# A change to a kernel

A Trainium2 kernel in Tile. Each change is traced through the code before it is run; then its result is given, and at the end why.

## The inputs

From the reference program:

~~~python
D_MODEL = 1024
BATCH = 1
SEQ = 512
DEPTH = 1
D_MIX = D_MODEL
D_RNN = D_MIX // 2
RNN_BLOCKS = 8
RNN_BW = D_RNN // RNN_BLOCKS
CONV_W = 4
RG_C = 8.0
D_ATT = D_MIX - D_RNN
HEAD_DIM = 64
N_HEADS = D_ATT // HEAD_DIM
Q_BLOCK = 128
D_FF = 2816
N_IN = 2 * D_RNN + 3 * D_ATT
EPS = 1e-6
kernel_name = "hybrid_rglru_stickbreaking_macaron"
_drawn_inputs = setup_inputs
def setup_inputs(seed: int = 0) -> dict:
    key = jax.random.key(seed)
    ks = jax.random.split(key, 24)
    f32 = jnp.float32
    def nrm(k, shape, scale):
        return jax.random.normal(k, shape, f32) * scale
    def gain(k, n):
        return 1.0 + 0.02 * jax.random.normal(k, (DEPTH, n), f32)
    a_base = jax.random.uniform(ks[13], (DEPTH, D_RNN), f32, 0.9, 0.999)
    s = a_base ** (1.0 / RG_C)
    rg_lambda = jnp.log(s) - jnp.log1p(-s)
    return {
        "x": nrm(ks[0], (BATCH, SEQ, D_MODEL), 1.0),
        "ffn1_norm": gain(ks[1], D_MODEL),
        "ffn1_w_gate": nrm(ks[2], (DEPTH, D_MODEL, D_FF), D_MODEL ** -0.5),
        "ffn1_w_up": nrm(ks[3], (DEPTH, D_MODEL, D_FF), D_MODEL ** -0.5),
        "ffn1_w_down": nrm(ks[4], (DEPTH, D_FF, D_MODEL), D_FF ** -0.5),
        "mix_norm": gain(ks[5], D_MODEL),
        "w_in": nrm(ks[6], (DEPTH, D_MODEL, N_IN), D_MODEL ** -0.5),
        "conv_w": nrm(ks[7], (DEPTH, CONV_W, D_RNN), CONV_W ** -0.5),
        "conv_b": nrm(ks[8], (DEPTH, D_RNN), 0.01),
        "rg_w_a": nrm(ks[9], (DEPTH, RNN_BLOCKS, RNN_BW, RNN_BW), RNN_BW ** -0.5),
        "rg_b_a": nrm(ks[10], (DEPTH, D_RNN), 0.01),
        "rg_w_x": nrm(ks[11], (DEPTH, RNN_BLOCKS, RNN_BW, RNN_BW), RNN_BW ** -0.5),
        "rg_b_x": nrm(ks[12], (DEPTH, D_RNN), 0.01),
        "rg_lambda": rg_lambda,
        "q_norm": gain(ks[14], HEAD_DIM),
        "k_norm": gain(ks[15], HEAD_DIM),
        "rnn_out_norm": gain(ks[16], D_RNN),
        "attn_out_norm": gain(ks[17], D_ATT),
        "w_out": nrm(ks[18], (DEPTH, D_MIX, D_MODEL), D_MIX ** -0.5),
        "ffn2_norm": gain(ks[19], D_MODEL),
        "ffn2_w_gate": nrm(ks[20], (DEPTH, D_MODEL, D_FF), D_MODEL ** -0.5),
        "ffn2_w_up": nrm(ks[21], (DEPTH, D_MODEL, D_FF), D_MODEL ** -0.5),
        "ffn2_w_down": nrm(ks[22], (DEPTH, D_FF, D_MODEL), D_FF ** -0.5),
    }
def setup_inputs(seed=0):
    import zlib
    import numpy as np
    out = dict(_drawn_inputs(seed))
    spreads = {}
    factors = {'ffn1_norm': 5.355,
     'mix_norm': 2.892,
     'rg_b_a': 64.0,
     'rg_b_x': 64.0,
     'q_norm': 8.0,
     'k_norm': 8.0,
     'rnn_out_norm': 133.124,
     'attn_out_norm': 137.052,
     'ffn2_norm': 30.559,
     'conv_b': 6.765}
    for name, (base, spread) in spreads.items():
        noise = np.random.default_rng([zlib.crc32(name.encode()), seed]).standard_normal(out[name].shape)
        drawn = base * np.exp(spread * noise) if base else spread * noise
        out[name] = __import__('jax').numpy.asarray(drawn.astype(out[name].dtype))
    for name, factor in factors.items():
        out[name] = (out[name] * factor).astype(out[name].dtype)
    return out
~~~

## The kernel

This version passes the check below.

~~~python
from contextlib import ExitStack, nullcontext
import concourse.bass as bass
import concourse.tile as tile
from concourse import mybir
from concourse.masks import make_identity
from concourse._compat import with_exitstack
F32 = mybir.dt.float32
F32R = mybir.dt.float32r
BF16 = mybir.dt.bfloat16
AF = mybir.ActivationFunctionType
ALU = mybir.AluOpType
PSUM = bass.MemoryType.PSUM
P = 128
T = 512
D = 1024
KD = D // P
DFF = 2816
NF = DFF // P
DR = 512
NJ = DR // P
NB = T // P
HD = 64
NH = 8
EPS = 1e-6
RG_C = 8.0
CHUNKS = [8, 7, 7]
WARM = 9
WEIGH = (1, 4, 5, 7, 9, 10, 13, 15, 16, 19)
FILL = (4, 8, 12, 16)
REST = (18, 23, 23)
C_G1, C_GM, C_G2 = 0, 8, 16
C_CW, C_CB, C_BA, C_BX, C_LAM = 24, 40, 44, 48, 52
C_RN, C_AN, C_QN, C_KN = 56, 60, 64, 65
NVEC = 66
@with_exitstack
def hybrid_layer_kernel(
    ctx: ExitStack,
    tc: tile.TileContext,
    xT: bass.AP,
    vecs: bass.AP,
    wg1: bass.AP,
    wu1: bass.AP,
    wd1: bass.AP,
    w_rg: bass.AP,
    w_qkv: bass.AP,
    bd_a: bass.AP,
    bd_x: bass.AP,
    w_out: bass.AP,
    wg2: bass.AP,
    wu2: bass.AP,
    wd2: bass.AP,
    out: bass.AP,
):
    nc = tc.nc
    const = ctx.enter_context(tc.tile_pool(name="const", bufs=1))
    wpool = ctx.enter_context(tc.tile_pool(name="wpool", bufs=3))
    xpool = ctx.enter_context(tc.tile_pool(name="xpool", bufs=1))
    stat = ctx.enter_context(tc.tile_pool(name="stat", bufs=2))
    banks = {}
    def psum(name, **tags):
        if banks:
            banks.pop("stack").close()
        banks["stack"] = ExitStack()
        banks["pool"] = banks["stack"].enter_context(
            tc.tile_pool(name=f"ps_{name}", bufs=1, space=PSUM, reuse_waits="tile")
        )
        banks["tags"] = tags
    def f32(ap):
        return ap.bitcast(F32)
    def bank(name, tag="b"):
        return banks["pool"].tile([P, T], F32, tag=tag, name=name, bufs=banks["tags"][tag])
    mhalf = const.tile([P, 8], F32, tag="mhalf", name="mhalf")
    nc.vector.memset(mhalf, -0.5)
    warm = const.tile([P, 8], F32, tag="warm", name="warm")
    nc.scalar.activation(warm, mhalf, AF.Sigmoid)
    vec = const.tile([P, NVEC], F32, tag="vec", name="vec")
    nc.sync.dma_start(vec, vecs)
    zero = const.tile([P, 1], F32, tag="zero", name="zero")
    nc.vector.memset(zero, 0.0)
    ones = const.tile([P, P], F32, tag="ones", name="ones")
    nc.vector.memset(ones, 1.0)
    ident = const.tile([P, P], F32, tag="ident", name="ident")
    make_identity(nc, ident)
    fut = const.tile([P, P], F32, tag="fut", name="fut")
    nc.vector.memset(fut, 0.0)
    nc.gpsimd.affine_select(
        out=fut, in_=fut, pattern=[[-1, P]], compare_op=ALU.is_gt, fill=-1e30, base=0, channel_multiplier=1
    )
    ident_b = const.tile([P, P], BF16, tag="ident_b", name="ident_b")
    nc.vector.tensor_copy(ident_b, ident)
    fut_b = const.tile([P, P], BF16, tag="fut_b", name="fut_b")
    nc.vector.tensor_copy(fut_b, fut)
    x = [xpool.tile([P, T], F32, tag=f"x{k}", name=f"x{k}") for k in range(KD)]
    def weights(src, name, n=KD * P):
        raw = wpool.tile([P, n], F32, tag="wr", name=f"r_{name}")
        nc.sync.dma_start(raw, src)
        hi = wpool.tile([P, n], F32R, tag="wh", name=f"h_{name}")
        nc.scalar.copy(hi, raw)
        lo = wpool.tile([P, n], F32R, tag="wl", name=f"l_{name}")
        nc.vector.tensor_sub(lo, raw, f32(hi))
        return hi, lo
    def weights_early(*args):
        with tc.high_priority(offset=200):
            return weights(*args)
    def mm3(out_, wh, wl, ah, al, start, stop):
        nc.tensor.matmul(out_, wh, ah, start=start, stop=False)
        nc.tensor.matmul(out_, wh, al, start=False, stop=False)
        nc.tensor.matmul(out_, wl, ah, start=False, stop=stop)
    class Normed:
        def __init__(self, name):
            self.name = name
            self.h, self.l = [], []
            self.acc = None
        def add(self, xk, gain, j):
            n = self.name
            h = xpool.tile([P, T], F32R, tag="xh", name=f"xh_{n}{j}", bufs=8)
            nc.scalar.activation(h, xk, AF.Copy, scale=gain)
            l = xpool.tile([P, T], F32R, tag="xl", name=f"xl_{n}{j}", bufs=8)
            nc.vector.scalar_tensor_tensor(
                l, xk, gain, f32(h), op0=ALU.mult, op1=ALU.subtract
            )
            self.h.append(h)
            self.l.append(l)
        def square(self, xk, j):
            n = self.name
            if self.acc is None:
                self.acc = stat.tile([P, T], F32, tag="sqa", name=f"sqa_{n}", bufs=1)
                nc.scalar.activation(self.acc, xk, AF.Square)
            else:
                sq = stat.tile([P, T], F32, tag="sq", name=f"sq_{n}{j}")
                nc.scalar.activation(sq, xk, AF.Square)
                nc.gpsimd.tensor_add(self.acc, self.acc, sq)
        def rsqrt(self, dim):
            n = self.name
            pt = bank(f"pst_{n}", "y")
            for b in range(NB):
                self.summed = nc.tensor.matmul(
                    pt[:, b : b + 1],
                    self.acc[:, b * P : (b + 1) * P],
                    ones[:, 0:1],
                    start=True,
                    stop=True,
                )
            m = stat.tile([P, NB], F32, tag="m", name=f"m_{n}")
            nc.vector.tensor_scalar(
                m, pt[:, 0:NB], 1.0 / dim, EPS, op0=ALU.mult, op1=ALU.add
            )
            r = stat.tile([P, NB], F32, tag="r", name=f"r_{n}")
            nc.gpsimd.tensor_tensor(r, m, mhalf[:, 0:NB], op=ALU.pow)
            self.r = r
        def spread(self):
            n, r = self.name, self.r
            pt = bank(f"psr_{n}", "y")
            for b in range(NB):
                self.spreading = nc.tensor.transpose(
                    pt[:, b * P : (b + 1) * P], r[:, b : b + 1].to_broadcast([P, P]), ident
                )
            rb = stat.tile([P, T], F32, tag="rb", name=f"rb_{n}", bufs=1)
            nc.scalar.copy(rb, pt)
            self.rb = rb
    def ffn(name, xn, wg, wu, wd, first, done):
        with tc.tile_pool(name=f"ffn_{name}", bufs=2, reuse_waits="tile") as fp:
            def products(f, between=None):
                n = f"{name}{f}"
                gh, gl = weights(wg[f], f"g{n}")
                uh, ul = weights(wu[f], f"u{n}")
                pg, pu = bank(f"pg{n}"), bank(f"pu{n}")
                for pt, wh, wl in ((pg, gh, gl), (pu, uh, ul)):
                    for k in range(KD):
                        s = slice(k * P, (k + 1) * P)
                        mm3(pt, wh[:, s], wl[:, s], xn.h[k], xn.l[k], k == 0, k == KD - 1)
                    if between and pt is pg:
                        between()
                return pg, pu
            ahead = first() if first else [products(0)]
            xn.rsqrt(D)
            ahead.append(products(len(ahead), xn.spread))
            rb = xn.rb
            f0 = 0
            for c, nf in enumerate(CHUNKS):
                hh, hl = [], []
                for f in range(f0, f0 + nf):
                    n = f"{name}{f}"
                    pg, pu = ahead[f] if f < len(ahead) else products(f)
                    g = fp.tile([P, T], F32, tag="g", name=f"gg{n}")
                    nc.vector.tensor_mul(g, pg, rb)
                    sg = fp.tile([P, T], F32, tag="sg", name=f"sg{n}")
                    nc.scalar.activation(sg, g, AF.Sigmoid)
                    u = fp.tile([P, T], F32, tag="u", name=f"uu{n}")
                    nc.vector.tensor_mul(u, pu, rb)
                    nc.vector.tensor_mul(u, u, g)
                    h = fp.tile([P, T], F32, tag="h", name=f"hf{n}")
                    nc.vector.tensor_mul(h, u, sg)
                    h_h = fp.tile([P, T], F32R, tag="hh", name=f"hh{n}", bufs=9)
                    nc.scalar.copy(h_h, h)
                    h_l = fp.tile([P, T], F32R, tag="hl", name=f"hl{n}", bufs=9)
                    nc.vector.tensor_sub(h_l, h, f32(h_h))
                    hh.append(h_h)
                    hl.append(h_l)
                last = c == len(CHUNKS) - 1
                for k in range(KD):
                    n = f"{name}{c}_{k}"
                    wh, wl = weights(wd[k, :, f0 * P : (f0 + nf) * P], f"d{n}", nf * P)
                    cuts = (0, T // 2, T) if last and done is None and k == KD - 1 else (0, T)
                    for t0, t1 in zip(cuts, cuts[1:]):
                        t = slice(t0, t1)
                        pt = bank(f"pd{n}_{t0}")
                        for i in range(nf):
                            s = slice(i * P, (i + 1) * P)
                            mm3(pt[:, t], wh[:, s], wl[:, s], hh[i][:, t], hl[i][:, t], i == 0, i == nf - 1)
                        nc.vector.scalar_tensor_tensor(
                            x[k][:, t], pt[:, t], 0.5, x[k][:, t], op0=ALU.mult, op1=ALU.add
                        )
                        if last and done is None:
                            nc.sync.dma_start(out[:, k, t], x[k][:, t])
                    if last and done is not None:
                        done(k)
                f0 += nf
    psum("ffn_a", b=6, y=2)
    pt = bank("warm")
    for _ in range(WARM):
        nc.tensor.matmul(pt[:, :P], ones, ones, start=True, stop=True)
    n1 = Normed("a")
    def first_products():
        with tc.tile_pool(name="first", bufs=1, reuse_waits="tile") as fi:
            ws = [(wg1, 0), (wu1, 0), (wg1, 1), (wu1, 1)]
            raw, hi, lo, pts = [], [], [], []
            last = None
            for i in range(len(ws)):
                raw.append(fi.tile([P, KD * P], F32, tag=f"wr{i}", name=f"first_r{i}"))
                hi.append(fi.tile([P, KD * P], F32R, tag=f"wh{i}", name=f"first_h{i}"))
                lo.append(fi.tile([P, KD * P], F32R, tag=f"wl{i}", name=f"first_l{i}"))
                pts.append(bank(f"first_p{i}"))
            for kk in range(KD // 2):
                s = slice(2 * kk * P, (2 * kk + 2) * P)
                nc.sync.dma_start(x[2 * kk], xT[:, 2 * kk, :])
                for i, (w, f) in enumerate(ws):
                    nc.sync.dma_start(raw[i][:, s], w[f][:, s])
                nc.sync.dma_start(x[2 * kk + 1], xT[:, 2 * kk + 1, :])
            for kk in range(KD // 2):
                s = slice(2 * kk * P, (2 * kk + 2) * P)
                ks = (2 * kk, 2 * kk + 1)
                for k in ks:
                    n1.add(x[k], vec[:, C_G1 + k : C_G1 + k + 1], k)
                    if k == ks[0]:
                        nc.vector.tensor_copy(hi[0][:, s], raw[0][:, s])
                        for i in range(1, len(ws)):
                            copied = nc.scalar.copy(hi[i][:, s], raw[i][:, s])
                            last = copied if kk == 1 else last
                        for i in range(len(ws)):
                            nc.vector.tensor_sub(lo[i][:, s], raw[i][:, s], f32(hi[i][:, s]))
                for k in ks:
                    s = slice(k * P, (k + 1) * P)
                    for wp, xp in ((hi, n1.h), (hi, n1.l), (lo, n1.h)):
                        for i in range(len(ws)):
                            nc.tensor.matmul(
                                pts[i],
                                wp[i][:, s],
                                xp[k],
                                start=k == 0 and wp is hi and xp is n1.h,
                                stop=k == KD - 1 and wp is lo,
                            )
            with tc.issue_after(last.ins):
                for k in range(KD):
                    n1.square(x[k], k)
        return [(pts[0], pts[1]), (pts[2], pts[3])]
    nm = Normed("m")
    def into(norm, c):
        def done(k):
            norm.add(x[k], vec[:, c + k : c + k + 1], k)
            norm.square(x[k], k)
        return done
    ffn("a", n1, wg1, wu1, wd1, first_products, into(nm, C_GM))
    mix = ctx.enter_context(ExitStack())
    mp = mix.enter_context(tc.tile_pool(name="mix", bufs=2, reuse_waits="tile"))
    lam = vec[:, C_LAM : C_LAM + NJ]
    sm = [mp.tile([P, NJ], F32, tag=f"lam{i}", name=f"lam{i}", bufs=1) for i in range(5)]
    nc.scalar.activation(sm[0], lam, AF.Abs)
    nc.scalar.activation(sm[0], sm[0], AF.Sigmoid, scale=-1.0)
    nc.vector.tensor_scalar(sm[1], sm[0], -1.0, 2.0, op0=ALU.mult, op1=ALU.add)
    nc.vector.reciprocal(sm[1], sm[1])
    nc.vector.tensor_mul(sm[1], sm[1], sm[0])
    nc.vector.tensor_mul(sm[2], sm[1], sm[1])
    nc.vector.tensor_scalar(sm[3], sm[2], 1.0 / 17, 1.0 / 15, op0=ALU.mult, op1=ALU.add)
    for d in (13, 11, 9, 7, 5, 3, 1):
        nc.vector.tensor_mul(sm[3], sm[3], sm[2])
        nc.vector.tensor_scalar_add(sm[3], sm[3], 1.0 / d)
    nc.vector.tensor_mul(sm[3], sm[3], sm[1])
    nc.vector.tensor_scalar(sm[4], lam, -1.0, 0.0, op0=ALU.mult, op1=ALU.max)
    nc.vector.scalar_tensor_tensor(sm[4], sm[3], 2.0, sm[4], op0=ALU.mult, op1=ALU.add)
    half_c = mp.tile([P, NJ], F32, tag="half_c", name="half_c", bufs=1)
    nc.vector.tensor_scalar_mul(half_c, sm[4], RG_C / 2)
    neg_c = mp.tile([P, NJ], F32, tag="neg_c", name="neg_c", bufs=1)
    nc.vector.tensor_scalar_mul(neg_c, sm[4], -RG_C)
    gq = mp.tile([P, 1], F32, tag="gq", name="gq", bufs=1)
    nc.vector.tensor_scalar_mul(gq, vec[:, C_QN : C_QN + 1], HD**-0.5)
    gk = vec[:, C_KN : C_KN + 1]
    def blockdiag(src, name):
        raw = wpool.tile([P, NJ * P], F32, tag="wr", name=f"bd{name}")
        nc.sync.dma_start(raw, src)
        hi = rp.tile([P, NJ * P], F32R, tag=f"bdh{name}", name=f"bdh{name}", bufs=1)
        nc.scalar.copy(hi, raw)
        lo = rp.tile([P, NJ * P], F32R, tag=f"bdl{name}", name=f"bdl{name}", bufs=1)
        nc.vector.tensor_sub(lo, raw, f32(hi))
        return hi, lo
    def v1(c):
        return vec[:, c : c + 1]
    rnn = ExitStack()
    rp = rnn.enter_context(tc.tile_pool(name="rnn", bufs=1, reuse_waits="tile"))
    tau = rp.tile([P, NJ, T], F32, tag="tau", name="tau")
    dec = rp.tile([P, NJ, T], F32, tag="dec", name="dec")
    ix, gel, conv = [], [], []
    def project(j, between=None):
        pts = []
        for c, n in ((j, "xr"), (NJ + j, "ga")):
            wh, wl = weights_early(w_rg[c], f"{n}{j}")
            pt = bank(f"p{n}{j}")
            for k in range(KD):
                s = slice(k * P, (k + 1) * P)
                mm3(pt, wh[:, s], wl[:, s], nm.h[k], nm.l[k], k == 0, k == KD - 1)
            pts.append(pt)
            if between and n == "xr":
                between()
        return pts
    def convolve(j, pr, pg):
        xr = rp.tile([P, T + 3], F32, tag="xr", name=f"xr{j}")
        nc.vector.memset(xr[:, 0:3], 0.0)
        nc.vector.tensor_mul(xr[:, 3:], pr, nm.rb)
        g = rp.tile([P, T], F32, tag=f"gel{j}", name=f"gel{j}")
        nc.vector.tensor_mul(g, pg, nm.rb)
        xc = rp.tile([P, T], F32, tag="xc", name=f"xc{j}", bufs=2)
        nc.gpsimd.tensor_scalar(
            xc, xr[:, 3:], v1(C_CW + 3 * NJ + j), v1(C_CB + j), op0=ALU.mult, op1=ALU.add
        )
        for w in range(3):
            nc.vector.scalar_tensor_tensor(
                xc, xr[:, w : w + T], v1(C_CW + w * NJ + j), xc, op0=ALU.mult, op1=ALU.add
            )
        xch = rp.tile([P, T], F32R, tag="xch", name=f"xch{j}", bufs=2)
        nc.scalar.copy(xch, xc)
        xcl = rp.tile([P, T], F32R, tag="xcl", name=f"xcl{j}", bufs=2)
        nc.vector.tensor_sub(xcl, xc, f32(xch))
        conv.append((xc, xch, xcl))
        g2 = rp.tile([P, T], F32, tag="g2", name=f"g2{j}")
        nc.scalar.activation(g2, g, AF.Square)
        k0 = 2.0 * (2.0 / 3.141592653589793) ** 0.5
        nc.gpsimd.tensor_scalar(g2, g2, k0 * 0.044715, k0, op0=ALU.mult, op1=ALU.add)
        nc.gpsimd.tensor_mul(g2, g2, g)
        nc.scalar.activation(g2, g2, AF.Sigmoid)
        nc.gpsimd.tensor_mul(g, g, g2)
        gel.append(g)
    def gate(j):
        xc, xch, xcl = conv[j]
        s = slice(j * P, (j + 1) * P)
        pa = bank(f"pa{j}")
        mm3(pa, bah[:, s], bal[:, s], xch, xcl, True, True)
        px = bank(f"px{j}")
        mm3(px, bxh[:, s], bxl[:, s], xch, xcl, True, True)
        nc.scalar.activation(dec[:, j, :], pa, AF.Sigmoid, bias=v1(C_BA + j))
        nc.scalar.activation(tau[:, j, :], dec[:, j, :], AF.Tanh, scale=half_c[:, j : j + 1])
        i = rp.tile([P, T], F32, tag=f"ix{j}", name=f"ix{j}")
        box["gate"] = nc.scalar.activation(i, px, AF.Sigmoid, bias=v1(C_BX + j))
        nc.gpsimd.tensor_mul(i, i, xc)
        ix.append(i)
    yrh, yrl = [], []
    box = {}
    yn = Normed("r")
    def recur():
        with tc.issue_after(box["gate"].ins):
            for j in range(NJ):
                nc.scalar.activation(dec[:, j, :], dec[:, j, :], AF.Exp, scale=neg_c[:, j : j + 1])
        last = nc.scalar.activation(tau, tau, AF.Sqrt)
        with tc.issue_after(last.ins):
            nc.scalar.activation(warm, mhalf, AF.Sigmoid)
        for j in range(NJ):
            nc.vector.tensor_mul(ix[j], ix[j], tau[:, j, :])
            nc.vector.scalar_tensor_tensor(
                ix[j], dec[:, j, :], 1.0, ix[j], op0=ALU.add, op1=ALU.mult
            )
            nc.vector.tensor_tensor_scan(
                tau[:, j, :], dec[:, j, :], ix[j], 0.0, op0=ALU.mult, op1=ALU.add
            )
            nc.gpsimd.tensor_mul(gel[j], gel[j], tau[:, j, :])
    def rnn_out():
        for j in range(NJ):
            h = xpool.tile([P, T], F32R, tag="xh", name=f"yrh{j}", bufs=8)
            nc.scalar.activation(h, gel[j], AF.Copy, scale=v1(C_RN + j))
            l = xpool.tile([P, T], F32R, tag="xl", name=f"yrl{j}", bufs=8)
            nc.vector.scalar_tensor_tensor(
                l, gel[j], v1(C_RN + j), f32(h), op0=ALU.mult, op1=ALU.subtract
            )
            yrh.append(h)
            yrl.append(l)
            yn.square(gel[j], j)
    qkT = {}
    for n in "qk":
        for p in "hl":
            qkT[n + p] = mp.tile([P, NJ, T], F32R, tag=f"{n}T{p}", name=f"{n}T{p}", bufs=1)
    v = []
    def project_qkv(c, n, between):
        pts = [bank(f"p{n}{b}", "y" if n == "k" and b < 2 else "b") for b in range(NB)]
        done = 0
        for kk in range(KD // 2):
            wh, wl = weights_early(w_qkv[c, kk], f"{n}{kk}")
            ks = (2 * kk, 2 * kk + 1)
            order = [(k, b) for k in ks for b in range(NB)]
            if kk == KD // 2 - 1:
                order = [(k, b) for b in range(NB) for k in ks]
            for k, b in order:
                t = slice(b * P, (b + 1) * P)
                s = slice((k % 2) * DR, (k % 2 + 1) * DR)
                mm3(pts[b], nm.h[k][:, t], nm.l[k][:, t], wh[:, s], wl[:, s], k == 0, k == KD - 1)
                done += 1
                if done in between:
                    between[done]()
        return pts
    def heads(ap):
        return ap.rearrange("p (h d) -> p h d", h=NH)
    def norm_heads(n, pts):
        nats = []
        for b in range(NB):
            rb = nm.r[:, b : b + 1]
            sq = rp.tile([P, DR], F32, tag="nsq", name=f"nsq{n}{b}", bufs=1)
            nc.scalar.activation(sq, pts[b], AF.Square, scale=rb)
            m = stat.tile([P, NH], F32, tag="m8", name=f"m8{n}{b}")
            nc.vector.tensor_reduce(m, heads(sq), axis=mybir.AxisListType.X, op=ALU.add)
            nc.vector.tensor_scalar(m, m, 1.0 / HD, EPS, op0=ALU.mult, op1=ALU.add)
            r = stat.tile([P, NH], F32, tag="r8", name=f"r8{n}{b}")
            nc.gpsimd.tensor_tensor(r, m, mhalf, op=ALU.pow)
            nat = rp.tile([P, DR], F32, tag=("xch", "xcl")[b % 2], name=f"nat{n}{b}", bufs=2)
            nc.vector.scalar_tensor_tensor(
                heads(nat),
                heads(pts[b]),
                rb,
                r.unsqueeze(2).to_broadcast([P, NH, HD]),
                op0=ALU.mult,
                op1=ALU.mult,
            )
            nats.append(nat)
        return nats
    def turn(n, nats):
        for b, nat in enumerate(nats):
            pt = bank(f"pt{n}{b}", "b" if n == "q" else "y")
            for j in range(NJ):
                s = slice(j * P, (j + 1) * P)
                nc.tensor.transpose(pt[:, s], nat[:, s], ident)
            gain = gq if n == "q" else gk
            dh = qkT[n + "h"][:, :, b * P : (b + 1) * P]
            dl = qkT[n + "l"][:, :, b * P : (b + 1) * P]
            src = pt.rearrange("p (j t) -> p j t", j=NJ)
            nc.scalar.activation(dh, src, AF.Copy, scale=gain)
            nc.vector.scalar_tensor_tensor(
                dl, src, gain, f32(dh), op0=ALU.mult, op1=ALU.subtract
            )
    pj = [project(0)]
    nm.rsqrt(D)
    pj.append(project(1, nm.spread))
    bah, bal = blockdiag(bd_a, "a")
    bxh, bxl = blockdiag(bd_x, "x")
    convolve(0, *pj[0])
    pj.append(project(2))
    convolve(1, *pj[1])
    gate(0)
    pj.append(project(3))
    convolve(2, *pj[2])
    gate(1)
    convolve(3, *pj[3])
    pq = project_qkv(0, "q", {8: lambda: gate(2), 16: lambda: gate(3)})
    nq = norm_heads("q", pq)
    pk = project_qkv(1, "k", {8: recur, 24: lambda: turn("q", nq)})
    nk = norm_heads("k", pk)
    pv = project_qkv(2, "v", {8: rnn_out, 27: lambda: turn("k", nk)})
    for b in range(NB):
        rb = nm.r[:, b : b + 1]
        v.append(mp.tile([P, DR], F32, tag=f"v{b}", name=f"v{b}", bufs=1))
        nc.scalar.activation(v[b], pv[b], AF.Copy, scale=rb)
    rnn.close()
    psum("att", z=4, w=3, y=1)
    def project_out(k, c, yh, yl, norm, tag, after=None):
        wh, wl = weights_early(w_out[k, :, c * DR : (c + 1) * DR], f"o{c}_{k}", DR)
        pt = bank(f"po{c}_{k}", tag)
        with tc.issue_after(after.ins) if after else nullcontext():
            for j in range(NJ):
                s = slice(j * P, (j + 1) * P)
                mm3(pt, wh[:, s], wl[:, s], yh[j], yl[j], j == 0, j == NJ - 1)
        tmp = ap.tile([P, T], F32, tag="yo", name=f"yo{c}_{k}", bufs=2)
        nc.vector.tensor_mul(tmp, pt, norm.rb)
        nc.gpsimd.tensor_add(x[k], x[k], tmp)
    W = 3 * P
    with tc.tile_pool(name="att", bufs=2, reuse_waits="tile") as ap:
        beta = {}
        yah, yal = [], []
        na = Normed("t")
        def weigh(qbs, pair):
            pzs = [bank(f"pz{qbs[0]}_{h}", "z") for h in pair]
            col = 0
            parts = []
            for qb in qbs:
                n = (qb + 1) * P
                nn = max(n, 256)
                parts.append((col, n))
                both = None
                for a, b in (("qh", "kh"), ("qh", "kl"), ("ql", "kh")):
                    with tc.issue_after(both.ins) if both else nullcontext():
                        for pz, h in zip(pzs, pair):
                            j, rows = h // 2, slice((h % 2) * HD, (h % 2 + 1) * HD)
                            both = nc.tensor.matmul(
                                pz[:, col : col + nn],
                                qkT[a][rows, j, qb * P : (qb + 1) * P],
                                qkT[b][rows, j, :nn],
                                start=a + b == "qhkh",
                                stop=False,
                            )
                for pz in pzs:
                    nc.tensor.matmul(pz[:, col + n - P : col + n], ident_b, fut_b, start=False, stop=True)
                col += n
            for pz, h in zip(pzs, pair):
                u = f"{qbs[0]}_{h}"
                s = ap.tile([P, T], F32, tag="s", name=f"s{u}")
                nc.scalar.activation(s[:, :col], pz[:, :col], AF.Sigmoid, scale=-1.0)
                be = ap.tile([P, T], F32, tag="be", name=f"be{u}", bufs=5)
                nc.scalar.activation(be[:, :col], pz[:, :col], AF.Sigmoid)
                rest = ap.tile([P, T], F32, tag="rest", name=f"rest{u}")
                for c, n in parts:
                    nc.vector.tensor_tensor_scan(
                        rest[:, c : c + n - 1][:, ::-1],
                        s[:, c + 1 : c + n][:, ::-1],
                        zero.to_broadcast([P, n - 1]),
                        1.0,
                        op0=ALU.mult,
                        op1=ALU.add,
                    )
                for c, n in parts:
                    w = be[:, c : c + n - 1]
                    nc.vector.tensor_mul(w, w, rest[:, c : c + n - 1])
                beta[qbs, h] = be
        def turn_weights(qbs, h, wt):
            be = beta.pop((qbs, h))
            pw = bank(f"pw{qbs[0]}_{h}", "w")
            nb = sum(qb + 1 for qb in qbs)
            for b in range(nb):
                turned = nc.tensor.transpose(
                    pw[:, b * P : (b + 1) * P], be[:, b * P : (b + 1) * P], ident
                )
            turns.append(turned)
            c = 0
            for qb in qbs:
                n = qb + 1
                src = pw[:, c * P : (c + n) * P].rearrange("p (b q) -> p b q", b=n)
                first = max(qb - 2, 0) * P
                q = slice(qb * P - first, (qb + 1) * P - first)
                nc.scalar.copy(wt[:, first : first + 4 * W].rearrange("p (b q) -> p b q", b=4)[:, :n, q], src)
                c += n
        def attend(pair, py, ws):
            for b in range(NB):
                for i, h in enumerate(pair):
                    nc.tensor.matmul(
                        py[i * HD : (i + 1) * HD, b * P :],
                        v[b][:, h * HD : (h + 1) * HD],
                        ws[i][:, b * W + b * P : b * W + T],
                        start=b == 0,
                        stop=b == NB - 1,
                    )
        def take(j, py):
            gain = v1(C_AN + j)
            h = xpool.tile([P, T], F32R, tag="xh", name=f"yah{j}", bufs=8)
            nc.scalar.activation(h, py, AF.Copy, scale=gain)
            l = xpool.tile([P, T], F32R, tag="xl", name=f"yal{j}", bufs=8)
            nc.vector.scalar_tensor_tensor(l, py, gain, f32(h), op0=ALU.mult, op1=ALU.subtract)
            yah.append(h)
            yal.append(l)
            na.square(py, j)
        pairs = [(h, h + 1) for h in range(0, NH, 2)]
        units = []
        for pair in pairs:
            units += [((3,), pair), ((2,), pair), ((1, 0), pair)]
        turns = []
        steps, fresh = 0, iter(units)
        def ahead():
            unit = next(fresh, None)
            if unit:
                weigh(*unit)
        yn.rsqrt(DR)
        yn.spread()
        project_out(0, 0, yrh, yrl, yn, "w")
        todo = 1
        ahead()
        ahead()
        for j, pair in enumerate(pairs):
            ws = []
            for h in pair:
                ws.append(ap.tile([P, 4 * W + P], F32, tag="wt", name=f"wt{h}", bufs=4))
            for qbs in ((3,), (2,), (1, 0)):
                for h, w in zip(pair, ws):
                    turn_weights(qbs, h, w)
                    if steps in WEIGH:
                        ahead()
                    if steps in FILL:
                        project_out(todo, 0, yrh, yrl, yn, "z")
                        todo += 1
                    steps += 1
            py = bank(f"py{j}", "y")
            attend(pair, py, ws)
            take(j, py)
        na.rsqrt(DR)
        na.spread()
        for k, step in zip(range(todo, KD), REST):
            project_out(k, 0, yrh, yrl, yn, "z", turns[step])
        n2 = Normed("b")
        done = into(n2, C_G2)
        for k in range(KD):
            after = None if k < 2 else na.summed if k == 2 else na.spreading
            project_out(k, 1, yah, yal, na, "zw"[k % 2], after)
            done(k)
    mix.close()
    psum("ffn_b", b=6, y=2)
    ffn("b", n2, wg2, wu2, wd2, None, None)
    banks["stack"].close()
_INS = [
    "xT", "vecs", "wg1", "wu1", "wd1", "w_rg", "w_qkv", "bd_a", "bd_x", "w_out", "wg2", "wu2", "wd2",
]
def _layout(x, ffn1_norm, ffn1_w_gate, ffn1_w_up, ffn1_w_down, mix_norm, w_in,
            conv_w, conv_b, rg_w_a, rg_b_a, rg_w_x, rg_b_x, rg_lambda,
            q_norm, k_norm, rnn_out_norm, attn_out_norm, w_out,
            ffn2_norm, ffn2_w_gate, ffn2_w_up, ffn2_w_down):
    import numpy as np
    def cols(v):
        return np.asarray(v).reshape(-1, P).T
    def by_block(w):
        k, n = w.shape
        return w.reshape(k // P, P, n // P, P).transpose(2, 1, 0, 3).reshape(n // P, P, k)
    w = np.asarray(w_in)[0]
    qkv = w[:, 2 * DR :].reshape(KD // 2, 2, P, 3, DR).transpose(3, 0, 2, 1, 4)
    vecs = np.concatenate(
        [
            cols(ffn1_norm[0]), cols(mix_norm[0]), cols(ffn2_norm[0]), cols(conv_w[0]),
            cols(conv_b[0]), cols(rg_b_a[0]), cols(rg_b_x[0]), cols(rg_lambda[0]),
            cols(rnn_out_norm[0]), cols(attn_out_norm[0]),
            cols(np.tile(np.asarray(q_norm[0]), 2)), cols(np.tile(np.asarray(k_norm[0]), 2)),
        ],
        axis=1,
    )
    def blockdiag(b):
        b = np.asarray(b)[0]
        o = np.zeros((P, NJ, P), b.dtype)
        for n in range(2 * NJ):
            r = (n % 2) * HD
            o[r : r + HD, n // 2, r : r + HD] = b[n]
        return o.reshape(P, NJ * P)
    a = {
        "xT": np.asarray(x)[0].T.reshape(KD, P, T).transpose(1, 0, 2),
        "vecs": vecs,
        "w_rg": by_block(w[:, : 2 * DR]),
        "w_qkv": qkv.reshape(3, KD // 2, P, 2 * DR),
        "bd_a": blockdiag(rg_w_a),
        "bd_x": blockdiag(rg_w_x),
        "w_out": by_block(np.asarray(w_out)[0]),
        "wg1": by_block(np.asarray(ffn1_w_gate)[0]),
        "wu1": by_block(np.asarray(ffn1_w_up)[0]),
        "wd1": by_block(np.asarray(ffn1_w_down)[0]),
        "wg2": by_block(np.asarray(ffn2_w_gate)[0]),
        "wu2": by_block(np.asarray(ffn2_w_up)[0]),
        "wd2": by_block(np.asarray(ffn2_w_down)[0]),
    }
    return {n: np.ascontiguousarray(a[n]) for n in _INS}
def kernel(**inputs):
    import numpy as np
    import concourse.bacc as bacc
    from concourse.bass_utils import run_bass_kernel_spmd
    laid = _layout(**inputs)
    nc = bacc.Bacc("TRN2", target_bir_lowering=False, num_devices=1)
    arrays, args = {}, []
    for name in _INS:
        a = laid[name]
        arrays[f"in_{name}"] = a
        args.append(nc.dram_tensor(f"in_{name}", a.shape, mybir.dt.from_np(a.dtype), kind="ExternalInput").ap())
    args.append(nc.dram_tensor("out_yT", (P, KD, T), F32, kind="ExternalOutput").ap())
    with tile.TileContext(nc, schedule_with_timeline_sim=True) as tc:
        hybrid_layer_kernel(tc, *args)
    r = run_bass_kernel_spmd(nc, [arrays], core_ids=[0])
    y = np.asarray(r.results[0]["out_yT"])
    return np.ascontiguousarray(y.transpose(1, 0, 2).reshape(D, T).T.reshape(1, T, D))
~~~

## The check

Each version is built for the chip and then run in the instruction-level simulator with its race detector on. The run must end, and the outputs must be finite and agree with the reference within bounds. A version can fail by a data race, a semaphore race, a deadlock, NaN or inf, wrong values, a read of memory that it has not written, or a refusal by the build. The simulator fills memory that was never written with NaN and refuses most reads of bytes that still belong to an earlier tile. Tile gives a tile its slot at its first write; tiles of one tag take their slots in the order in which the code first writes them, while other ready work may be reordered; a deadlock over slots is found when the kernel is built.

## Change 1, to the kernel above

~~~diff
--- before.py
+++ after.py
@@ -23,7 +23,8 @@
 NH = 8
 EPS = 1e-6
 RG_C = 8.0
-CHUNKS = [8, 7, 7]
+CHUNKS = [6, 6, 6, 4]
+TH = T // 2
 WARM = 9
 WEIGH = (1, 4, 5, 7, 9, 10, 13, 15, 16, 19)
 FILL = (4, 8, 12, 16)
@@ -94,9 +95,11 @@
     def weights(src, name, n=KD * P):
         raw = wpool.tile([P, n], F32, tag="wr", name=f"r_{name}")
         nc.sync.dma_start(raw, src)
-        hi = wpool.tile([P, n], F32R, tag="wh", name=f"h_{name}")
+        return parts(raw, name, n)
+    def parts(raw, name, n):
+        hi = wpool.tile([P, n], F32R, tag="wh", name=f"h_{name}", bufs=4)
         nc.scalar.copy(hi, raw)
-        lo = wpool.tile([P, n], F32R, tag="wl", name=f"l_{name}")
+        lo = wpool.tile([P, n], F32R, tag="wl", name=f"l_{name}", bufs=4)
         nc.vector.tensor_sub(lo, raw, f32(hi))
         return hi, lo
     def weights_early(*args):
@@ -109,7 +112,7 @@
     class Normed:
         def __init__(self, name):
             self.name = name
-            self.h, self.l = [], []
+            self.h, self.l = {}, {}
             self.acc = None
         def add(self, xk, gain, j):
             n = self.name
@@ -119,8 +122,7 @@
             nc.vector.scalar_tensor_tensor(
                 l, xk, gain, f32(h), op0=ALU.mult, op1=ALU.subtract
             )
-            self.h.append(h)
-            self.l.append(l)
+            self.h[j], self.l[j] = h, l
         def square(self, xk, j):
             n = self.name
             if self.acc is None:
@@ -159,64 +161,128 @@
             nc.scalar.copy(rb, pt)
             self.rb = rb
     def ffn(name, xn, wg, wu, wd, first, done):
+        def products(f, between=None):
+            n = f"{name}{f}"
+            gh, gl = weights(wg[f], f"g{n}")
+            uh, ul = weights(wu[f], f"u{n}")
+            pg, pu = (bank(f"{p}{n}", "y" if between else "b") for p in ("pg", "pu"))
+            for pt, wh, wl in ((pg, gh, gl), (pu, uh, ul)):
+                for k in range(KD):
+                    s = slice(k * P, (k + 1) * P)
+                    mm3(pt, wh[:, s], wl[:, s], xn.h[k], xn.l[k], k == 0, k == KD - 1)
+                if between and pt is pg:
+                    between()
+            return pg, pu
+        ahead = first() if first else [products(0)]
+        xn.rsqrt(D)
+        ahead.append(products(len(ahead), xn.spread))
+        rb = xn.rb
         with tc.tile_pool(name=f"ffn_{name}", bufs=2, reuse_waits="tile") as fp:
-            def products(f, between=None):
+            def hidden(f, out_):
                 n = f"{name}{f}"
-                gh, gl = weights(wg[f], f"g{n}")
-                uh, ul = weights(wu[f], f"u{n}")
-                pg, pu = bank(f"pg{n}"), bank(f"pu{n}")
-                for pt, wh, wl in ((pg, gh, gl), (pu, uh, ul)):
-                    for k in range(KD):
-                        s = slice(k * P, (k + 1) * P)
-                        mm3(pt, wh[:, s], wl[:, s], xn.h[k], xn.l[k], k == 0, k == KD - 1)
-                    if between and pt is pg:
-                        between()
-                return pg, pu
-            ahead = first() if first else [products(0)]
-            xn.rsqrt(D)
-            ahead.append(products(len(ahead), xn.spread))
-            rb = xn.rb
+                if f == len(ahead):
+                    ahead.append(products(f))
+                pg, pu = ahead[f]
+                g = fp.tile([P, T], F32, tag="g", name=f"gg{n}")
+                nc.vector.tensor_mul(g, pg, rb)
+                sg = fp.tile([P, T], F32, tag="sg", name=f"sg{n}")
+                nc.scalar.activation(sg, g, AF.Sigmoid)
+                u = fp.tile([P, T], F32, tag="u", name=f"uu{n}")
+                nc.vector.tensor_mul(u, pu, rb)
+                nc.vector.tensor_mul(u, u, g)
+                nc.vector.tensor_mul(out_, halves(u), halves(sg))
+            def halves(ap):
+                return ap.rearrange("p (c t) -> p c t", c=2)
+            def operands(f, i):
+                n = f"{name}{f}"
+                b = fp.tile([P, 8, TH], F32, tag="b", name=f"b{n}")
+                hidden(f, b[:, 0:2, :][:, ::-1, :])
+                hidden(f + 1, b[:, 2:4, :])
+                nc.vector.tensor_sub(
+                    b[:, 4:8:2, :], b[:, 1:4:2, :], b[:, 0:1, :].to_broadcast([P, 2, TH])
+                )
+                for o, t, m in ((5, 4, 3), (7, 5, 2)):
+                    nc.vector.scalar_tensor_tensor(
+                        b[:, o, :], b[:, t, :], -1.0, b[:, m, :], op0=ALU.mult, op1=ALU.subtract
+                    )
+                h = fp.tile([P, 7, TH], F32R, tag=f"bh{i}", name=f"bh{n}", bufs=1)
+                l = fp.tile([P, 7, TH], F32R, tag=f"bl{i}", name=f"bl{n}", bufs=1)
+                for c in (slice(0, 3), slice(3, 7)):
+                    r = b[:, c.start + 1 : c.stop + 1, :]
+                    nc.scalar.copy(h[:, c, :], r)
+                    nc.vector.tensor_sub(l[:, c, :], r, f32(h[:, c, :]))
+                return h, l
+            B11, B21, B22, T1, T2, T3, T4 = range(7)
+            def down(k, col, m, bs, last):
+                n = f"{name}{col}_{k}"
+                w = m * P
+                raw = fp.tile([P, 4, w], F32, tag="wd", name=f"rd{n}")
+                nc.sync.dma_start(raw, wd[k, :, 4 * col * P : 4 * col * P + 4 * w])
+                sums = fp.tile([P, 4, w], F32, tag="ws", name=f"sd{n}")
+                nc.vector.tensor_add(
+                    sums[:, 1:3, :], raw[:, 2:3, :].to_broadcast([P, 2, w]), raw[:, 0:4:3, :][:, ::-1, :]
+                )
+                nc.vector.tensor_add(sums[:, 0, :], raw[:, 0, :], sums[:, 1, :])
+                nc.vector.tensor_add(sums[:, 3, :], raw[:, 1, :], sums[:, 0, :])
+                flat = "p s w -> p (s w)"
+                srcs = (raw[:, 0:2, :], sums[:, 0:2, :], sums[:, 2:4, :], raw[:, 3:4, :])
+                ws = []
+                banks_ = [bank(f"pd{n}_{c}", "y")[:, :TH] for c in range(2)]
+                lo_, hi_ = x[k], x[k + KD // 2]
+                def product(pt, group, half, b, start):
+                    if group == len(ws):
+                        src = srcs[group]
+                        ws.append(parts(src.rearrange(flat), f"d{n}_{group}", src.shape[1] * w))
+                    wh, wl = ws[group]
+                    for i in range(m):
+                        s = slice((half * m + i) * P, (half * m + i + 1) * P)
+                        bh, bl = bs[i][0][:, b, :], bs[i][1][:, b, :]
+                        for q, (p, a) in enumerate(((wh, bh), (wh, bl), (wl, bh))):
+                            nc.tensor.matmul(
+                                pt, p[:, s], a, start=start and i == 0 and q == 0,
+                                stop=i == m - 1 and q == 2, skip_group_check=True,
+                            )
+                def collect(pt, xk, half, by):
+                    t = slice(half * TH, (half + 1) * TH)
+                    nc.vector.scalar_tensor_tensor(
+                        xk[:, t], pt, by, xk[:, t], op0=ALU.mult, op1=ALU.add
+                    )
+                u, v = banks_
+                steps = [
+                    [(u, 0, 0, B11, True), (lo_, 0, 0.5)],
+                    [(v, 0, 1, B21, True), (lo_, 0, 0.5)],
+                    [(u, 1, 0, T2, False), (lo_, 1, 0.5)],
+                    [(v, 1, 1, T1, True), (hi_, 1, -0.5)],
+                    [(u, 2, 0, T3, False), (hi_, 1, -0.5)],
+                    [(v, 2, 1, B22, False), (lo_, 1, 0.5)],
+                    [(u, 3, 0, T4, False), (hi_, 0, -0.5)],
+                ]
+                for p, c in steps:
+                    def step(p=p, c=c):
+                        product(*p)
+                        collect(p[0], *c)
+                    yield step
             f0 = 0
             for c, nf in enumerate(CHUNKS):
-                hh, hl = [], []
-                for f in range(f0, f0 + nf):
-                    n = f"{name}{f}"
-                    pg, pu = ahead[f] if f < len(ahead) else products(f)
-                    g = fp.tile([P, T], F32, tag="g", name=f"gg{n}")
-                    nc.vector.tensor_mul(g, pg, rb)
-                    sg = fp.tile([P, T], F32, tag="sg", name=f"sg{n}")
-                    nc.scalar.activation(sg, g, AF.Sigmoid)
-                    u = fp.tile([P, T], F32, tag="u", name=f"uu{n}")
-                    nc.vector.tensor_mul(u, pu, rb)
-                    nc.vector.tensor_mul(u, u, g)
-                    h = fp.tile([P, T], F32, tag="h", name=f"hf{n}")
-                    nc.vector.tensor_mul(h, u, sg)
-                    h_h = fp.tile([P, T], F32R, tag="hh", name=f"hh{n}", bufs=9)
-                    nc.scalar.copy(h_h, h)
-                    h_l = fp.tile([P, T], F32R, tag="hl", name=f"hl{n}", bufs=9)
-                    nc.vector.tensor_sub(h_l, h, f32(h_h))
-                    hh.append(h_h)
-                    hl.append(h_l)
+                bs = [operands(f0 + 2 * i, i) for i in range(nf // 2)]
+                f0 += nf
                 last = c == len(CHUNKS) - 1
-                for k in range(KD):
-                    n = f"{name}{c}_{k}"
-                    wh, wl = weights(wd[k, :, f0 * P : (f0 + nf) * P], f"d{n}", nf * P)
-                    cuts = (0, T // 2, T) if last and done is None and k == KD - 1 else (0, T)
-                    for t0, t1 in zip(cuts, cuts[1:]):
-                        t = slice(t0, t1)
-                        pt = bank(f"pd{n}_{t0}")
-                        for i in range(nf):
-                            s = slice(i * P, (i + 1) * P)
-                            mm3(pt[:, t], wh[:, s], wl[:, s], hh[i][:, t], hl[i][:, t], i == 0, i == nf - 1)
-                        nc.vector.scalar_tensor_tensor(
-                            x[k][:, t], pt[:, t], 0.5, x[k][:, t], op0=ALU.mult, op1=ALU.add
-                        )
-                        if last and done is None:
-                            nc.sync.dma_start(out[:, k, t], x[k][:, t])
-                    if last and done is not None:
-                        done(k)
-                f0 += nf
-    psum("ffn_a", b=6, y=2)
+                if not last:
+                    ahead.append(products(f0))
+                for k in range(0, KD // 2, 2):
+                    two = [list(down(k + i, (f0 - nf) // 2, nf // 2, bs, last)) for i in range(2)]
+                    for r in (slice(0, 2), slice(2, 4), slice(4, 6), slice(6, 7)):
+                        for steps in two:
+                            for step in steps[r]:
+                                step()
+                    if last:
+                        for i in range(2):
+                            for kk in (k + i, k + i + KD // 2):
+                                if done is None:
+                                    nc.sync.dma_start(out[:, kk, :], x[kk])
+                                else:
+                                    done(kk)
+    psum("ffn_a", b=4, y=4)
     pt = bank("warm")
     for _ in range(WARM):
         nc.tensor.matmul(pt[:, :P], ones, ones, start=True, stop=True)
@@ -271,6 +337,7 @@
             norm.square(x[k], k)
         return done
     ffn("a", n1, wg1, wu1, wd1, first_products, into(nm, C_GM))
+    psum("mix", b=6, y=2)
     mix = ctx.enter_context(ExitStack())
     mp = mix.enter_context(tc.tile_pool(name="mix", bufs=2, reuse_waits="tile"))
     lam = vec[:, C_LAM : C_LAM + NJ]
@@ -613,7 +680,7 @@
             project_out(k, 1, yah, yal, na, "zw"[k % 2], after)
             done(k)
     mix.close()
-    psum("ffn_b", b=6, y=2)
+    psum("ffn_b", b=4, y=4)
     ffn("b", n2, wg2, wu2, wd2, None, None)
     banks["stack"].close()
 _INS = [
@@ -629,6 +696,15 @@
     def by_block(w):
         k, n = w.shape
         return w.reshape(k // P, P, n // P, P).transpose(2, 1, 0, 3).reshape(n // P, P, k)
+    def by_pairs(w):
+        b = by_block(w).reshape(KD, P, NF, P)
+        o, f0 = [], 0
+        for nf in CHUNKS:
+            order = [f0 + i for i in (*range(0, nf, 2), *range(1, nf, 2))]
+            half = [b[c : c + KD // 2][:, :, order].reshape(KD // 2, P, nf * P) for c in (0, KD // 2)]
+            o += half
+            f0 += nf
+        return np.concatenate(o, axis=2)
     w = np.asarray(w_in)[0]
     qkv = w[:, 2 * DR :].reshape(KD // 2, 2, P, 3, DR).transpose(3, 0, 2, 1, 4)
     vecs = np.concatenate(
@@ -657,10 +733,10 @@
         "w_out": by_block(np.asarray(w_out)[0]),
         "wg1": by_block(np.asarray(ffn1_w_gate)[0]),
         "wu1": by_block(np.asarray(ffn1_w_up)[0]),
-        "wd1": by_block(np.asarray(ffn1_w_down)[0]),
+        "wd1": by_pairs(np.asarray(ffn1_w_down)[0]),
         "wg2": by_block(np.asarray(ffn2_w_gate)[0]),
         "wu2": by_block(np.asarray(ffn2_w_up)[0]),
-        "wd2": by_block(np.asarray(ffn2_w_down)[0]),
+        "wd2": by_pairs(np.asarray(ffn2_w_down)[0]),
     }
     return {n: np.ascontiguousarray(a[n]) for n in _INS}
 def kernel(**inputs):
~~~

### Trace

1. The hunks in order.
 - `CHUNKS = [6, 6, 6, 4]`, `TH = 256`: chunk lengths and token halves.
 - `weights`/`parts`: `wh` and `wl` go to 4 slots; the split becomes a function taking any fp32 source.
 - `Normed.h/.l`: lists become dicts keyed by `j`.
 - `ffn`: `products` moves out of the pool and uses tag `y` when `between` is given. New `hidden`, `operands`, `down`; new tags `b`, `bh*`, `bl*`, `wd`, `ws`.
 - PSUM pools: `ffn_a` and `ffn_b` become b=4, y=4; a new `mix` pool has b=6, y=2.
 - `_layout`: `wd1`, `wd2` go through `by_pairs`.

2. `CHUNKS` sums to 22 = `NF`; every start (0, 6, 12, 18) and length is even, so `operands(f0 + 2*i, i)` covers f0..f0+nf-1. `parts` is also a local name inside `weigh`, but that assignment is local to `weigh`, which never calls the function.

3. Dicts: `n1.add(x[k], ..., k)` sets keys 0..7. In `first_products`, `xp is n1.h` still compares identity, and `xp[k]` indexes by key. `done` runs in order 0,4,1,5,2,6,3,7, so a list would have been permuted; with `self.h[j]`, `nm.h[k]` remains block k. The 8 `xh` slots are all free for `nm`, because the last read of `n1.h` is in `products(21)`, written before the last chunk's downs.

4. PSUM, first pass. Tag `b`: `warm`, `first_p0..3` are five tiles for four slots; `warm` has only its own matmuls, so `first_p3` takes its slot. Tag `y`: `pst`, `pg2`, `psr`, `pu2` are four for four slots, first written in that order. Could `psr` wait on `pu2`? No: it has a slot of its own. `hidden(0)` and `hidden(1)` then release the four `b` banks, and `hidden(3)` finds `len(ahead) == 3` and makes `products(3)`. After chunk 0, `products(6)` is appended at `len(ahead) == 6` and holds two `b` banks until the next chunk; the downs use only `y`. Later chunks append 12 and 18 on the same terms.
 Second pass: `products(0)` in `b`; `pst`, `pg1`, `psr`, `pu1` in `y`. This closes likewise.

5. Down banks: two generators are listed, each with u and v: four `y` banks. The first steps write u0, v0, u1, v1, matching creation order. The next pair waits for step 7 of the previous pair, which needs nothing from the next pair. All 8 banks are 4+4, then 6+2, then 4+3+1, then 4+4.

6. Weight slots. The slices `(0,2),(2,4),(4,6),(6,7)` make each `k` use one group, then the other `k` the same group. A `wh` tile is read only in the two adjacent steps that follow its creation, so four slots cannot cycle. `wd` and `ws` have two slots for the two `k`; the next pair's loads wait for group 3 of the previous pair, which is already in the program. `bh0..2` with one slot are rewritten by `operands` of the next chunk, after all downs. No cycle.

7. Operand values. With B the hidden matrix (rows: even f, odd f; columns: token halves), `b[:, 0:2, :][:, ::-1, :]` receives halves 0 and 1, so b1=B11, b0=B12; b2=B21, b3=B22. The subtraction over `4:8:2` and `1:4:2` gives b4=B11-B12, b6=B22-B12. The loop gives b5=-b4-b3=-(B11-B12+B22), and b7=-b5-b2=B11-B12+B22-B21. All eight planes are written before the copies; `h` index i holds plane i+1 through slices 0:3 and 3:7. That matches `B11..T4 = range(7)`.

8. Weight layout. `by_block` gives [out block, partition, f block, column]; `order` puts even f first, then odd. Each chunk holds the low output half, then the high half, 2·nf·128 columns, which equals 4·m·128. `col` is 0, 3, 6, 9, so the offset `4*col*P` is 0, 1536, 3072, 4608, and the end 4608+1024=5632 is the array width. Planes: raw0=A11, raw1=A12, raw2=A21, raw3=A22.
 `raw[:, 0:4:3, :][:, ::-1, :]` is (raw3, raw0): sums1=A21+A22, sums2=A21+A11. Then sums0=A11+A21+A22, sums3=A12+sums0.

9. The seven products.
 - u=A11·B11, v=A12·B21, both into low/first: A11B11+A12B21, correct.
 - u += sums0·b5: A11B11-(A11+A21+A22)(B11-B12+B22), added to low/second.
 - v=sums1·b4=(A21+A22)(B11-B12), subtracted from high/second. v then gains sums3·B22, added to low/second. Total low/second: the A11 terms are B11-B11+B12-B22+B22=B12. A21 gives -B11+B12-B22+B11-B12+B22=0, A22 the same, and A12 gives B22. Correct.
 - u += sums2·b6; high/second is minus (u+v at step 4). A11: B12-B22+B22-B12=0. A21: -(B11-B12+B22)+(B22-B12)+(B11-B12)=-B12. A22: -(B11-B12+B22)+B11-B12=-B22. Negated: A21B12+A22B22, correct.
 - u += A22·b7: A21 gives -B11, A22 gives -B21; negated for high/first: A21B11+A22B21. Correct.

10. Accumulation state. `start` is true only at i=0, q=0 of steps 1, 2 and 4. Does step 3 add to u after `stop`? The Trainium skill's PSUM page says the last flag has no observable effect and bits stay set until another first matmul; u is alone in its bank, so it adds. The same page permits a synchronised mid-group read. Tile orders each `collect` before the next write of that bank. Step 4's start on v follows step 2's `collect`, which has already consumed A12·B21.

11. Space. `wpool`: 12288+16384+16384=45056. `xpool`: 49152. `const`: about 2380. `stat`: about 8384. FFN pool: g/sg/u 12288, `b` 16384, `bh`/`bl` 6·7168=43008, `wd` 12288, `ws` 12288, giving 96256. Total about 201228 bytes. The `first` pool closes before the FFN pool opens.
 In the mixer: `mix` about 41080 and `rnn` about 59404, with the others about 205456. The Trainium skill's SBUF page gives about 208 KiB usable, 212992. Both fit, the tighter one by some 7 KiB.

12. Legality. Matmuls take F32R tiles written as F32R by `scalar.copy` and `tensor_sub`, 256 columns into half a bank. Each Vector instruction has at most one PSUM tensor (`pg`, `pu` or `pt`). `src.rearrange(flat)` covers adjacent planes. The load puts `wd[k, :, a:a+4*w]`, shape [128, 4w], into `raw`, shape [128, 4, w]: equal element counts and order, but different ranks. Whether the builder insists on equal ranks is not printed; that remains open. `skip_group_check` is likewise a keyword whose acceptance is not shown.

13. Pool change and end. `psum("mix", ...)` closes `ffn_a` after its last `collect`, and `nm.rsqrt` then uses the new `y`. `out[:, kk, :]` is stored for k and k+4 over both pairs: all eight blocks, each after its seven steps. The seven-product scheme raises rounding error by a small factor; the three-term split keeps operands near fp32, so a bound breach is not indicated.

14. Forecast. No fault was followed to a failure. The riskiest access is the reopened accumulation in u and v; it closes by `start` being true only on steps 1, 2 and 4, with the bits left set. Residual risk is the load of unequal ranks, then the error margin. A pass is expected.

Verdict before the run: it passes the check (chance of passing: 82 in 100).

### Result

The version passed the check. It also gave the right result on a Trainium2 chip.

## Why change 1 passed

A near version deadlocked:

~~~text
DeadlockException: Deadlock detected!
Tile pa2_3823 (needed by I-3824, InstMatmult from kernel.py::109) is waiting for a slot of tag 'b' of pool 'ps_ffn_a' (bufs=4); all of that tag's slots are held by pq0_3789, pq1_3790, pq2_3791, pq3_3792.
Tile natq0_3946 (needed by I-3947, InstTensorScalarPtr from kernel.py::497) is waiting for a slot of tag 'xch' of pool 'rnn' (bufs=2); all of that tag's slots are held by xch2_3746, xch3_3779.
Tile h_v0_4191 (needed by I-4192, InstTensorCopy from kernel.py::101) is waiting for a slot of tag 'wh' of pool 'wpool' (bufs=4); all of that tag's slots are held by h_k0_3981, h_k1_4033, h_k2_4063, h_k3_4121.
[cut]
~~~

From that version to this one:

~~~diff
--- before.py
+++ after.py
@@ -113,5 +113,5 @@
         def __init__(self, name):
             self.name = name
-            self.h, self.l = [], []
+            self.h, self.l = {}, {}
             self.acc = None
         def add(self, xk, gain, j):
@@ -123,6 +123,5 @@
                 l, xk, gain, f32(h), op0=ALU.mult, op1=ALU.subtract
             )
-            self.h.append(h)
-            self.l.append(l)
+            self.h[j], self.l[j] = h, l
         def square(self, xk, j):
             n = self.name
@@ -227,11 +226,12 @@
                 nc.vector.tensor_add(sums[:, 3, :], raw[:, 1, :], sums[:, 0, :])
                 flat = "p s w -> p (s w)"
+                srcs = (raw[:, 0:2, :], sums[:, 0:2, :], sums[:, 2:4, :], raw[:, 3:4, :])
                 ws = []
-                for src in (raw[:, 0:2, :], sums[:, 0:2, :], sums[:, 2:4, :], raw[:, 3:4, :]):
-                    c = src.shape[1]
-                    ws.append(parts(src.rearrange(flat), f"d{n}_{len(ws)}", c * w))
                 banks_ = [bank(f"pd{n}_{c}", "y")[:, :TH] for c in range(2)]
                 lo_, hi_ = x[k], x[k + KD // 2]
                 def product(pt, group, half, b, start):
+                    if group == len(ws):
+                        src = srcs[group]
+                        ws.append(parts(src.rearrange(flat), f"d{n}_{group}", src.shape[1] * w))
                     wh, wl = ws[group]
                     for i in range(m):
@@ -338,4 +338,5 @@
         return done
     ffn("a", n1, wg1, wu1, wd1, first_products, into(nm, C_GM))
+    psum("mix", b=6, y=2)
     mix = ctx.enter_context(ExitStack())
     mp = mix.enter_context(tc.tile_pool(name="mix", bufs=2, reuse_waits="tile"))
~~~

The easiest place to break is PSUM in the mixer. `ffn_a` is cut to `b=4, y=4`, and `project_qkv(0, "q", ...)` fills four `b` banks before its call at 8 runs `gate(2)`, which needs `pa2` and `px2`. The added `psum("mix", b=6, y=2)` supplies those two; `gate(3)` reuses them once `gate(2)`'s activations have read them.

The near version lacks that line, and its message still names pool `ps_ffn_a` with `bufs=4`. `pa2` waits for a `b` slot held by `pq0` to `pq3`. Those are released only after `norm_heads`, whose `natq0` waits for an `xch` slot held by `xch2` and `xch3`. Those are read by `gate(2)` and `gate(3)`, so the wait closes on itself. The `h_v0` line, waiting behind the k weights, is likely downstream. The rule comes from the message and the code's tags. The kernel before the change was protected by `psum("ffn_a", b=6, y=2)`, which stayed open into the mixer.

The near version's lists would also have put blocks into `nm.h` in the order 0, 4, 1, 5; `self.h[j]` prevents this. That effect was not run, as the build stopped first.

The trace in hindsight. The forecast was right. Steps 7 to 10 decided it: the seven products and the accumulation into u and v recount correctly. 

The real slot risk was left unexamined. Step 13 only notes that `psum("mix", ...)` closes `ffn_a`; nothing counts four `pq` banks plus `pa2` and `px2` against six, nor ties `natq0` to the `xch` slots. Step 14 instead names the reopened accumulation as riskiest. Step 3 does close the permuted-list risk.

The result settles step 12's doubts: the unequal-rank load and `skip_group_check` are accepted. It also settles step 13's guess on rounding for this check, and the chip run gave the right result too.

To carry over. When a change resizes a PSUM pool that stays open into a later phase, count that phase's live banks per tag, including those of helpers called mid-loop, and follow what releases each one.
